# A change to a kernel

A Trainium2 kernel in Tile. Each change is traced through the code before it is run; then its result is given, and at the end why.

## The inputs

From the reference program:

~~~python
D_MODEL = 1024
BATCH = 1
SEQ = 256
DEPTH = 2
GRID_W = 64
CTX_LEN = 256
EPS = 1e-6
N_Q_HEADS = 8
N_KV_HEADS = 2
HEAD_DIM = 64
Q_PER_KV = N_Q_HEADS // N_KV_HEADS
ATTN_WIDTH = N_Q_HEADS * HEAD_DIM
KV_WIDTH = N_KV_HEADS * HEAD_DIM
Q_BLOCK = 128
ROPE_THETA = 10000.0
POOL_WINDOWS = (2, 4, 8, 16)
POOL_GROUP = 128
POOL_WIDTH = POOL_GROUP * len(POOL_WINDOWS)
SG_GROUPS = 4
SG_GROUP_WIDTH = 128
SG_CHUNK = 128
SG_WIDTH = SG_GROUPS * SG_GROUP_WIDTH
CONV_WIDTH = 512
CONV_K = 3
EVEN_IN = ATTN_WIDTH + 2 * KV_WIDTH + POOL_WIDTH
ODD_IN = 2 * SG_WIDTH + 3 * CONV_WIDTH
MIX_WIDTH = ATTN_WIDTH + POOL_WIDTH
N_GROUPS = 4
EXPERTS_PER_GROUP = 4
N_EXPERTS = N_GROUPS * EXPERTS_PER_GROUP
TOP_K = 2
D_EXPERT = 256
ROPE_THETA_2 = 500000.0
NEG_INF = -1e30
NORM_EPS = 1e-6
POS_OFFSET_MAX = 512
PARTIAL_ROT = HEAD_DIM // 4
N_BRANCH = 4
BRANCH_W = 4 * HEAD_DIM
D_FF = 4 * D_MODEL
MLA_HEADS = 4
MLA_NOPE = 64
MLA_ROPE = 32
MLA_V = 64
MLA_Q_LORA = 256
MLA_KV_LORA = 128
def setup_inputs(seed=0):
    out = dict(first_inputs(seed))
    for name, value in second_inputs(seed + 1).items():
        if name != "x":
            out[name + "_2"] = value
    return out
def setup_inputs(seed=0):
    import zlib
    import numpy as np
    out = dict(_drawn_inputs(seed))
    spreads = {}
    factors = {'q_gain': 6.211,
     'k_gain': 5.76,
     'sg_gain': 2.795,
     'router_g_b': 8.0,
     'router_e_b': 8.0,
     'norm1_g_2': 2.725,
     'mla_q_norm_g_2': 8.0,
     'mla_kv_norm_g_2': 8.0,
     'fox_f_bias_2': 3.177,
     'final_g_2': 2.725}
    for name, (base, spread) in spreads.items():
        noise = np.random.default_rng([zlib.crc32(name.encode()), seed]).standard_normal(out[name].shape)
        drawn = base * np.exp(spread * noise) if base else spread * noise
        out[name] = __import__('jax').numpy.asarray(drawn.astype(out[name].dtype))
    for name, factor in factors.items():
        out[name] = (out[name] * factor).astype(out[name].dtype)
    return out
~~~

## The kernel

This version passes the check below. Parts that the changes do not touch are left out, as marked.

~~~python
from contextlib import ExitStack
import numpy as np
import concourse.bass as bass
import concourse.tile as tile
from concourse import mybir
from concourse.bass import ds
from concourse._compat import with_exitstack
F32 = mybir.dt.float32
F32R = mybir.dt.float32r
BF16 = mybir.dt.bfloat16
I32 = mybir.dt.int32
AF = mybir.ActivationFunctionType
# ... lines 13 to 15 left out
D = 1024
S = 256
NK = 8
EPS = 1e-6
NEG = -1.0e30
CAP = 64
# ... lines 22 to 25 left out
CT = {}
def _lay(table, sizes):
    at = 0
    for name, n in sizes:
        table[name] = (at, n)
        at += n
    return at
NPF = _lay(PF, [("c", 8), ("cc", 8), ("mod_b0", 48), ("mod_b1", 48), ("n1g", 16), ("n2g", 16),
                ("pool_scale", 4), ("sg_gain", 4), ("conv", 12), ("n1g2", 16), ("n2g2", 16),
                ("fing", 8), ("qng", 4), ("kvng", 2)])
NPB = _lay(PB, [("qg", 64), ("kg", 64), ("sg_b", 512), ("rb0", 20), ("rb1", 20),
                ])
NCT = _lay(CT, [("ident", 128), ("ones", 128), ("tri", 512), ("inv", 56), ("cmask", 32),
                ("fb", 8)])
C1T = {}
NC1 = _lay(C1T, [("stri", 128), ("sel", 2), ("cos2d", 128), ("sin2d", 128), ("slot", 64), ("first", 4)])
NCB = 128 + 128 + 30 + 512
def build(tc, I, O, stop=None, probe=None):
    nc = tc.nc
    V, A, G, T = nc.vector, nc.scalar, nc.gpsimd, nc.tensor
    es = ExitStack()
    with es:
        const = es.enter_context(tc.tile_pool(name="const", bufs=1))
        ring = es.enter_context(tc.tile_pool(name="ring", bufs=4))
        stage = es.enter_context(tc.tile_pool(name="stage", bufs=1))
        psum = es.enter_context(tc.tile_pool(name="psum", bufs=1, space=PSUM))
        def acc(name="acc"):
            return psum.tile([128, 512], F32, name=name, tag="acc", bufs=2)
        def ops(name="ops"):
            return psum.tile([128, 512], F32, name=name, tag="O", bufs=1)
        def sps(name="sps"):
            return psum.tile([128, 512], F32, name=name, tag="S", bufs=3)
        def tps(name="tps"):
            return psum.tile([128, 512], F32, name=name, tag="T", bufs=2)
        def P(name, ap):
            if probe:
                probe(name, ap)
        cst = const.tile([128, NCT], F32, name="cst")
        pf = const.tile([128, NPF], F32, name="pf")
        cb = const.tile([128, NCB], BF16, name="cb")
# ... lines 66 to 72 stand in the diff
                return cst1[:, a:a + n]
            a, n = CT[name]
            return cst[:, a:a + n]
        def F(name):
            a, n = PF[name]
# ... lines 78 to 100 stand in the diff
        def chunk(name, j, n=2048):
            t = slot_tile()
            nc.sync.dma_start(t[:, :n], I[name][j])
            return t
        def split(src, hi, lo):
            A.copy(hi, src)
            V.tensor_sub(lo, src, hi.bitcast(F32))
        stages = [stage]
        sturn = [0]
        def chunk2(name, j, n=1024):
            t = chunk(name, j, 2 * n)
            out = []
            for i in range(2):
# ... lines 114 to 119 left out
                out.append((hi, lo))
# ... lines 121 to 125 left out
        def mm3(out, ws, xs, first, last, skip=False):
# ... lines 127 to 129 left out
        def pair(shape, name, pool, bufs=1):
            return (pool.tile(shape, F32R, name=name + "h", tag=name + "h", bufs=bufs),
                    pool.tile(shape, F32R, name=name + "l", tag=name + "l", bufs=bufs))
        def token_linear(name, j0, a, done, ncol=512, alloc=acc):
            blocks = (0, 1)
            pss = {b: alloc("tm") for b in blocks}
            nh = 2048 // ncol
            for k in range(NK):
                if k % nh == 0:
                    w = chunk2(name, j0 + k // nh)
                kk = k % nh
                ww = pick(w[kk // (nh // 2)], lambda z: z[:, ncol * (kk % (nh // 2)):ncol * (kk % (nh // 2)) + ncol])
                for b in blocks:
                    for n, aa in enumerate(a):
                        at = pick(aa, lambda z: z[:, k, 128 * b:128 * b + 128])
                        ps = pss[b][:, n * ncol:n * ncol + ncol]
                        first = k == 0 and n == 0
                        T.matmul(ps, at[0], ww[0], start=first, stop=False, skip_group_check=True)
                        T.matmul(ps, at[1], ww[0], start=False, stop=False, skip_group_check=True)
                        T.matmul(ps, at[0], ww[1], start=False, stop=k == NK - 1, skip_group_check=True)
            for b in blocks:
                done(b, pss[b])
        def feature_linear(name, j, a):
            w = chunk2(name, j)
            ps = acc("fm")
            for mm in range(2):
                for k in range(NK):
# ... lines 157 to 180 stand in the diff
                A.activation(out[0][:, k], f, AF.Identity, bias=shift[:, k:k + 1])
                V.scalar_tensor_tensor(out[1][:, k], f, shift[:, k:k + 1], out[0][:, k].bitcast(F32),
                                       op0=ALU.add, op1=ALU.subtract)
        cpad = c1.tile([128, NK, 32], F32, name="cpad")
        V.memset(cpad, 0.0)
        A.activation(cpad[:, :, 0], F("c"), AF.Silu)
        A.activation(cpad[:, :, 1], F("cc"), AF.Silu)
        mods = [c1.tile([128, 48, 2], F32, name=f"mod{i}") for i in range(2)]
        selm = C("sel")
        def mod_block(layer, j, small):
            ps = acc("mps")
            for h in range(2):
                w = chunk(f"mod{layer}", 2 * j + h).rearrange("p (k n) -> p k n", k=4)
                for k in range(4):
                    T.matmul(ps[32 * k:32 * k + 32, :], cpad[:, 4 * h + k, :], w[:, k, :],
                             start=(h == 0), stop=(h == 1), tile_position=(0, 32 * k))
            ms = small.tile([128, 512], F32, name="ms", tag="ms", bufs=2)
            A.copy(ms, ps)
            p2 = acc("m2")
            for q in range(4):
                T.matmul(p2[:, 2 * q:2 * q + 2], ms[:, 128 * q:128 * q + 128], selm,
                         start=True, stop=True)
            b = F(f"mod_b{layer}")[:, 4 * j:4 * j + 4]
            V.tensor_tensor(mods[layer][:, 4 * j:4 * j + 4, :],
                            p2[:, 0:8].rearrange("p (a b) -> p a b", b=2),
                            b.unsqueeze(2).to_broadcast([128, 4, 2]), op=ALU.add)
# ... lines 207 to 213 left out
        def moe(layer, a, work, between):
            small = work
# ... lines 216 to 227 left out
            for b in range(2):
                for q in range(2):
                    tp = tps("atp")
# ... lines 231 to 236 left out
            def t(n, name):
                return small.tile([128, 2, n], F32, name=name, tag=name)
# ... lines 239 to 242 left out
            first = C("first").unsqueeze(1).to_broadcast([128, 2, 4])
# ... lines 244 to 285 left out
            sel, cw = t(16, "sel"), t(16, "cw")
            og4 = og.unsqueeze(3).to_broadcast([128, 2, 4, 4])
            V.tensor_tensor(sel.rearrange("p b (g j) -> p b g j", g=4), og4,
                            sel4.unsqueeze(2).to_broadcast([128, 2, 4, 4]), op=ALU.mult)
            V.tensor_tensor(cw.rearrange("p b (g j) -> p b g j", g=4), og4,
                            w4.unsqueeze(2).to_broadcast([128, 2, 4, 4]), op=ALU.mult)
            rp = tps("rank")
            stri = C("stri")
            T.matmul(rp[:, 0:16], stri, sel[:, 0], start=True, stop=True)
            T.matmul(rp[:, 16:32], stri, sel[:, 1], start=True, stop=False)
            T.matmul(rp[:, 16:32], ones, sel[:, 0], start=False, stop=True)
            T.matmul(rp[:, 32:48], ones, sel[:, 0], start=True, stop=False)
            T.matmul(rp[:, 32:48], ones, sel[:, 1], start=False, stop=True)
            rk = t(16, "rk")
            cn = small.tile([128, 16], F32, name="cn", tag="cn")
            V.scalar_tensor_tensor(rk, sel, 1024.0, rp[:, 0:32].rearrange("p (b n) -> p b n", b=2),
                                   op0=ALU.mult, op1=ALU.add)
            V.tensor_scalar(rk, rk, -1024.0, None, op0=ALU.add)
            V.tensor_copy(cn, rp[:, 32:48])
            P(f"cw{layer}", cw)
# ... lines 306 to 322 stand in the diff
                    for i in range(per):
                        k = per * q + i
                        m = 0
                        for b in range(2):
                            for part in (ah, al):
                                T.matmul(gp_[:, w * i:w * i + w], part[:, b, 128 * k:128 * k + 128],
                                         oh[:, b].rearrange("p e s -> p (e s)"),
                                         start=(m == 0), stop=(m == 3))
                                m += 1
                    (A.copy if q % 2 else V.tensor_copy)(
                        xg[:, per * q:per * q + per].rearrange("p k s -> p (k s)"), gp_)
                return xg
            ys = [sps("y0"), sps("y1"), sps("y2"), tps("y3")]
            def experts(x_, s0, gus, dns, spread, first, last):
                gu = acc("gu")
# ... lines 338 to 346 left out
                sg = small.tile([128, 256], F32, name="sg", tag="sg", bufs=2)
# ... lines 348 to 350 left out
                tp = tps("htp")
# ... lines 352 to 374 left out
                for m in range(NK):
                    for n in range(2):
                        T.matmul(ys[m // 2][:, S * (m % 2):S * (m % 2) + S],
                                 yg[n][:, 128 * m:128 * m + 128], back,
                                 start=(first and m % 2 == 0 and n == 0), stop=last and n == 1,
                                 skip_group_check=True)
# ... lines 381 to 385 left out
            def prepare(q):
                oh, ow = slots(4, rk[:, :, 4 * q:4 * q + 4], cw[:, :, 4 * q:4 * q + 4])
                quarter[q] = gather(oh, 4), ow
            prepare(0)
            for pair_ in range(8):
# ... lines 391 to 393 left out
                xg, ow = quarter[q]
# ... lines 395 to 408 left out
            src, dst = cnt, ov2
            for sh in (1, 2, 4, 8):
                V.tensor_copy(dst[:, 0:sh], src[:, 0:sh])
                V.tensor_tensor(dst[:, sh:], src[:, sh:], src[:, 0:16 - sh], op=ALU.add)
                src, dst = dst, src
# ... lines 414 to 439 left out
            for b in range(2):
                V.tensor_tensor(rks[:, b], picked("pk", rk[:, b].unsqueeze(1).to_broadcast(blk3)), off,
                                op=ALU.add)
                V.tensor_copy(cws_[:, b], picked("pk", cw[:, b].unsqueeze(1).to_broadcast(blk3)))
            ints = small.tile([128, 9], I32, name="ints", tag="ints")
            V.tensor_copy(ints[:, 0:1], cum[:, 15:16])
            V.tensor_copy(ints[:, 1:9], eid)
            def overflow(i, first, last):
# ... lines 448 to 450 left out
                oh, ow = slots(2, rks[:, :, 2 * i:2 * i + 2], cws_[:, :, 2 * i:2 * i + 2])
                xo = gather(oh, 2)
                def dyn(name, idx):
                    t = slot_tile()
                    nc.sync.dma_start(t, I[name][idx].rearrange("o p n -> (o p) n"))
                    return t
                experts(xo, 0, lambda h, e: dyn(f"gu{layer}", ds(eids[e] * 2 + h, 1)),
                        lambda e: dyn(f"dn{layer}", ds(eids[e], 1)),
                        lambda b: ow[:, b].rearrange("p e s -> p (e s)"), first, last)
            over = nc.values_load_multi_w_load_instructions(ints[0:1, 0:1], min_val=0, max_val=8)[1][0]
            with tc.If(over > 0):
                ys = [sps("y0"), sps("y1"), sps("y2"), tps("y3")]
                overflow(0, True, True)
                collect()
                with tc.If(over > 2):
                    ys = [sps("y0"), sps("y1"), sps("y2"), tps("y3")]
                    for i in range(1, 4):
# ... lines 468 to 497 stand in the diff
                V.tensor_reduce(ss, sq, axis=AX.X, op=ALU.add)
# ... lines 499 to 529 stand in the diff
                tp = tps("qtp")
                for j in range(4):
                    T.transpose(tp[:, 128 * j:128 * j + 128],
                                qr[:, b, 2 * j:2 * j + 2].rearrange("p h d -> p (h d)"), ident)
                (A.copy if b else V.tensor_copy)(qT[:, :, 128 * b:128 * b + 128],
# ... lines 535 to 544 stand in the diff
                        T.matmul(sp, qT[64 * g:64 * g + 64, j, 128 * b:128 * b + 128],
                                 kT[64 * g:64 * g + 64, :], start=True, stop=True)
                        mx = wk.tile([128, 3], F32, name="mx", tag="mx", bufs=4)
                        V.tensor_reduce(mx[:, 0:1], sp, axis=AX.X, op=ALU.max)
                        V.tensor_scalar(mx[:, 0:1], mx[:, 0:1], -0.125, None, op0=ALU.mult)
                        pr = wk.tile([128, 512], F32, name="p0", tag="p0", bufs=3)
                        A.activation(pr, sp, AF.Exp, bias=mx[:, 0:1], scale=0.125,
                                     accum_out=mx[:, 1:2])
                        V.reciprocal(mx[:, 2:3], mx[:, 1:2])
                        V.tensor_scalar(pr, pr, mx[:, 2:3], None, op0=ALU.mult)
# ... lines 555 to 588 stand in the diff
                    m = 2 * cj + mm
                    residual(m, ps[:, S * mm:S * mm + S], mods[0][:, 16 + m:17 + m, 0])
        P("h1", xT)
# ... lines 592 to 598 stand in the diff
        if stop == "m0":
            b1.close()
            return
# ... lines 602 to 608 stand in the diff
            sq = wk.tile([128, 8, 128], F32, name="vsq")
            A.activation(sq, vf, AF.Square)
            ss = wk.tile([128, 8], F32, name="vss")
            V.tensor_reduce(ss, sq, axis=AX.X, op=ALU.add)
            A.activation(ss, ss, AF.Sqrt, bias=epst, scale=1.0 / 128)
            V.reciprocal(ss, ss)
            V.tensor_tensor(vf, vf, ss.unsqueeze(2).to_broadcast([128, 8, 128]), op=ALU.mult)
            sgw = wk.tile([128, 4, 128], F32, name="sgw")
            nc.scalar.dma_start(sgw, I["sg_w"])
            sT = wk.tile([128, 4, S], F32, name="sT")
            for g in range(4):
                ps = tps("sgp")
                for b in range(2):
                    T.matmul(ps[:, 128 * b:128 * b + 128], vt[:, b, g], sgw[:, g], start=True, stop=True)
                V.scalar_tensor_tensor(
                    sT[:, g].rearrange("p (b t) -> p b t", b=2),
                    ps[:, :S].rearrange("p (b t) -> p b t", b=2), F("sg_gain")[:, g:g + 1],
                    B("sg_b")[:, 128 * g:128 * g + 128].unsqueeze(1).to_broadcast([128, 2, 128]),
                    op0=ALU.mult, op1=ALU.add)
            mix = pair([128, NK, S], "mix", wk)
# ... lines 629 to 631 left out
            cv = F("conv")
            for part in range(4):
                for cj in range(2):
# ... lines 635 to 637 left out
                    if part in (0, 3):
# ... lines 639 to 641 left out
                        split(f, mix[0][:, o:o + 2], mix[1][:, o:o + 2])
                    elif part == 1:
                        A.copy(hx[:, two], pv)
                    else:
                        V.tensor_tensor(z[:, two], pv, hx[:, two], op=ALU.mult)
                        for m in (2 * cj, 2 * cj + 1):
                            A.activation(zc[:, m], z[:, m], AF.Copy, scale=cv[:, 4 + m:5 + m])
                            V.scalar_tensor_tensor(zc[:, m, 1:S], z[:, m, 0:S - 1], cv[:, m:m + 1],
# ... lines 650 to 656 stand in the diff
                for mm in range(2):
                    m = 2 * cj + mm
                    residual(m, ps[:, S * mm:S * mm + S], mods[1][:, 16 + m:17 + m, 0])
# ... lines 660 to 674 stand in the diff
    V, A, G, T = nc.vector, nc.scalar, nc.gpsimd, nc.tensor
    const, ring, xT = E["const"], E["ring"], E["xT"]
    acc, sps, tps, ops, P, C, F = (E[n] for n in ("acc", "sps", "tps", "ops", "P", "C", "F"))
    ident, identb, causal, cmpm, hsel = (E[n] for n in ("ident", "identb", "causal", "cmpm", "hsel"))
    rms, split, pick, tile_of, mm3, pair = (E[n] for n in ("rms", "split", "pick", "tile_of", "mm3", "pair"))
    chunk2, token_linear, feature_linear = E["chunk2"], E["token_linear"], E["feature_linear"]
    with ExitStack() as es:
        wk = es.enter_context(tc.tile_pool(name="b2", bufs=1))
# ... lines 683 to 685 left out
        nc.scalar.dma_start(posi, I["pos"])
        V.tensor_copy(posf, posi)
        V.tensor_tensor(ang, C("inv").rearrange("p (b n) -> p b n", b=2),
                        posf.unsqueeze(2).to_broadcast([128, 2, 28]), op=ALU.mult)
# ... lines 690 to 711 left out
        def gained(gain):
            hi, lo = pair([128, NK, S], "act", wk)
            for k in range(NK):
                g = gain[:, k:k + 1]
                A.activation(hi[:, k], xT[:, k], AF.Copy, scale=g)
                V.scalar_tensor_tensor(lo[:, k], xT[:, k], g, hi[:, k].bitcast(F32), op0=ALU.mult,
# ... lines 718 to 726 stand in the diff
        stage_b = es.enter_context(tc.tile_pool(name="stage_b", bufs=1))
        E["stages"].append(stage_b)
        fxp = wk.tile([128, 2, 96], F32, name="fxp")
        G.memset(fxp, 0.0)
# ... lines 731 to 746 stand in the diff
                else:
                    V.tensor_scalar(out, ps, rt[:, b:b + 1], None, op0=ALU.mult)
            zr = at.tile([128, 2, 1088], F32, name="zr", tag="zr")
            zv = at.tile([128, 2, 536], F32, name="zv", tag="zv")
# ... lines 751 to 758 left out
            for j in range(3):
                token_linear(f"tm{l}", 2 * j, (a,), tm_done(j), alloc=sps if j == 1 else acc)
            w = chunk2(f"tr{l}", 0, 352)
            for b in range(2):
                ps = sps("tm")
# ... lines 764 to 770 left out
            def rope(x, nh, a0, half):
# ... lines 772 to 774 left out
                s_ = sinT[:, :, a0:a0 + half].unsqueeze(2).to_broadcast(shape)
# ... lines 776 to 784 left out
            kr = at.tile([128, 2, 32], F32, name="kr", tag="kr")
# ... lines 786 to 802 left out
            for b in range(2):
# ... lines 804 to 808 left out
                tp = tps("qit")
                for i in range(3):
                    src = z[:, 768 + 128 * i:896 + 128 * i] if i < 2 else dup4.rearrange("p a d -> p (a d)")
                    T.transpose(tp[:, 128 * i:128 * i + 128], src, ident)
                A.copy(qiT[:, :, 128 * b:128 * b + 128], tp[:, 0:384].rearrange("p (i t) -> p i t", i=3))
                for q in range(2):
                    tp = tps("qkt")
                    for i in range(4):
                        src = dup[:, i].rearrange("p a d -> p (a d)") if q else z[:, 128 * i:128 * i + 128]
# ... lines 818 to 823 left out
            A.activation(gate, zv[:, :, 512:524], AF.Tanh, scale=0.5)
# ... lines 825 to 827 left out
            V.tensor_tensor(fx, zv[:, :, 524:528],
                            C("fb")[:, 4 * l:4 * l + 4].unsqueeze(1).to_broadcast([128, 2, 4]), op=ALU.add)
            V.scalar_tensor_tensor(fy, fx, -1.0, fx, op0=ALU.mult, op1=ALU.min)
            A.activation(fy, fy, AF.Exp)
            A.activation(fy, fy, AF.Ln, bias=1.0)
            V.tensor_scalar(fx, fx, 0.0, None, op0=ALU.min)
            V.tensor_tensor(fxp.rearrange("p b (c h) -> p b c h", c=3)[:, :, :, 0:4],
                            fx.unsqueeze(2).to_broadcast([128, 2, 3, 4]),
                            fy.unsqueeze(2).to_broadcast([128, 2, 3, 4]), op=ALU.subtract)
            cps = tps("cum")
# ... lines 838 to 841 left out
            A.copy(c3, cps[0:96, :S])
            V.tensor_tensor(cr, cps[0:96, :S], c3, op=ALU.subtract)
            A.copy(c3[32:64], cr[32:64])
            A.copy(c3[64:96], cr[64:96])
            V.tensor_tensor(cr[64:96], cr[64:96], c3[64:96], op=ALU.subtract)
# ... lines 847 to 854 stand in the diff
            small_norm(ckv, 1, F("kvng")[:, l:l + 1])
            wu = ring.tile([128, 2048], F32, name="w", tag="w")
            nc.sync.dma_start(wu[:, :1280], I[f"mla{l}"])
# ... lines 858 to 860 left out
            for b in range(2):
                ps = acc("uq")
# ... lines 863 to 865 left out
                A.activation(mq[:, b].rearrange("p h d -> p (h d)"), ps[:, :384], AF.Copy, scale=96.0 ** -0.5)
                ps = sps("ukv")
# ... lines 868 to 870 left out
                A.copy(mv[:, b].rearrange(HD, d=64), pv[:, :, 64:128])
                G.tensor_copy(mk[:, b, :, 64:96], kr[:, b].unsqueeze(1).to_broadcast([128, 4, 32]))
# ... lines 873 to 875 left out
            for b in range(2):
                for src, dst, eng in ((mq[:, b], mqT, V.tensor_copy), (mk[:, b], mkT, A.copy)):
                    tp = tps("mqt")
# ... lines 879 to 882 left out
            for b in range(2):
                nk = 128 * (b + 1)
                dst = sc[:, 0:128] if b == 0 else sc[:, 128:384]
# ... lines 886 to 905 left out
            def best(b):
                s0, s1 = (0, 128) if b == 0 else (128, 384)
                src = sc[:, s0:s1]
                for r in range(8):
# ... lines 910 to 912 left out
                    src = scw[:, s0:s1]
# ... lines 914 to 959 left out
            flip = [0]
            def attend(score, vals, po, mask=None, gates=None, guard=False, first=True, last=True):
# ... lines 962 to 965 left out
                for g in range(2):
                    if mask is None:
                        for c0 in (0, 256):
                            T.matmul(sp[g][:, c0:c0 + 128], identb, causal, start=False, stop=c0 > 0,
                                     skip_group_check=True)
# ... lines 971 to 987 left out
                for g in range(2):
# ... lines 989 to 995 left out
                    tp = tps("ptp")
# ... lines 997 to 1061 left out
            tp = tps("cpt")
# ... lines 1063 to 1094 left out
            for n in (2, 1, 0, 3):
                gts = []
                for q in range(4):
# ... lines 1098 to 1100 left out
                    gts.append(gt)
                w = chunk2(f"wb{l}", n)
                for q in range(4):
                    ps = acc("lf")
# ... lines 1105 to 1113 left out
            mx2 = pair([128, NK, S], "act", wk)
            for q in range(4):
                z = mixs[q].rearrange("p (m t) -> p m t", m=2)
                hi, lo = pick(mx2, lambda z: z[:, 2 * q:2 * q + 2])
                A.activation(hi, z, AF.Copy, scale=0.5)
                V.scalar_tensor_tensor(lo, z, 0.5, hi.bitcast(F32), op0=ALU.mult, op1=ALU.subtract)
            for cj in range(4):
                ps = feature_linear(f"wo{l}", cj, mx2)
                V.tensor_tensor(xT[:, 2 * cj:2 * cj + 2].rearrange("p m t -> p (m t)"), ps,
                                xT[:, 2 * cj:2 * cj + 2].rearrange("p m t -> p (m t)"), op=ALU.add)
            P(f"xa{l}", xT)
            ph.close()
# ... lines 1126 to 1132 stand in the diff
            def up(cj):
                ps = feature_linear(f"up{l}", cj, a)
                hr = ml.tile([128, 2, S], F32, name="hr", tag="hr", bufs=2)
                hf = hr.rearrange("p m t -> p (m t)")
                A.activation(hf, ps, AF.Relu)
                V.tensor_tensor(hf, hf, hf, op=ALU.mult)
                hid[cj] = pair([128, 2, S], "hid", ml, bufs=2)
                split(hr, hid[cj][0], hid[cj][1])
            def down(cj):
                w = chunk2(f"dw{l}", cj)
                hp = hid.pop(cj)
# ... lines 1144 to 1155 left out
            for q in range(4):
                xs = xT[:, 2 * q:2 * q + 2].rearrange("p m t -> p (m t)")
                dr = ml.tile([128, 2, S], F32, name="dr", tag="dr", bufs=2)
                V.tensor_tensor(dr, dn[q].rearrange("p (m t) -> p m t", m=2),
                                r2.unsqueeze(1).to_broadcast([128, 2, S]), op=ALU.mult)
# ... lines 1161 to 1167 stand in the diff
def host_layout(inp):
    f = lambda n: np.ascontiguousarray(np.asarray(inp[n]))
    W = {}
    def stat(w):
# ... lines 1172 to 1184 left out
    pb = np.zeros((128, NPB), np.float32)
    def put(t, table, name, v):
        at, n = table[name]
        t[:, at:at + n] = v
    mod_b = f("mod_b")
    conv = f("conv_w")[0][:, 0]
    for name, v in (("c", fm(f("c"))), ("cc", fm(f("c_ctx"))), ("mod_b0", fm(mod_b[0])),
                    ("mod_b1", fm(mod_b[1])), ("n1g", fm(f("norm1_g"))), ("n2g", fm(f("norm2_g"))),
# ... lines 1193 to 1197 left out
    qg, kg = f("q_gain")[0], f("k_gain")[0]
# ... lines 1199 to 1203 left out
    xT = lambda x: x[0].T.reshape(NK, 128, S).transpose(1, 0, 2)
# ... lines 1205 to 1222 left out
    ow = f("odd_w_in")[0]
# ... lines 1224 to 1236 left out
    fmc = np.concatenate([FOX + r(0, 256), FOX + r(256, 512), MLA + r(0, 256)])
    uq, ukv = f("mla_w_uq_2"), f("mla_w_ukv_2")
    for l in range(2):
# ... lines 1240 to 1245 left out
        W[f"mla{l}"] = np.concatenate([kcols(uq[l]), ukv[l]], 1)
        cw = f("nsa_cmp_w_2")[l].reshape(2, 16, 128, 64)
        ck = cw[0].transpose(1, 0, 2)
        W[f"cmpk{l}"] = np.concatenate([ck, ck], 2).reshape(128, 2048)
# ... lines 1250 to 1256 left out
    c1 = np.zeros((128, NC1), np.float32)
    p, q = r(128)[:, None], r(128)[None, :]
    put(c, CT, "ident", p == q)
    put(c, CT, "ones", 1.0)
    t = r(S)[None, :]
    put(c, CT, "tri", np.concatenate([(p <= t), (p + 128 <= t)], 1))
    put(c1, C1T, "stri", p < q)
    put(c1, C1T, "sel", np.concatenate([p % 32 == 0, p % 32 == 1], 1))
    inv = (10000.0 ** (-np.arange(0, 32, 2, dtype=np.float32) / np.float32(32))).astype(np.float32)
    cs, sn = [], []
    for b in range(2):
        tok = b * 128 + r(128)
        row = (tok // 64).astype(np.float32)[:, None] * inv
        col = (tok % 64).astype(np.float32)[:, None] * inv
        row, col = row.astype(np.float64), col.astype(np.float64)
        cs.append(np.concatenate([np.cos(row), np.cos(row), np.cos(col), np.cos(col)], 1))
        sn.append(np.concatenate([-np.sin(row), np.sin(row), -np.sin(col), np.sin(col)], 1))
    put(c1, C1T, "cos2d", np.concatenate(cs, 1))
    put(c1, C1T, "sin2d", np.concatenate(sn, 1))
    band = np.zeros((S, 4, S), np.float32)
    for g, wd in enumerate((2, 4, 8, 16)):
        for tt in range(S):
            lo, hi = max(tt - wd // 2, 0), min(tt + wd - wd // 2, S)
            band[lo:hi, g, tt] = 1.0 / (hi - lo)
            band[tt, g, tt] -= 1.0
    W["band"] = band.reshape(2, 128, 4, S).transpose(1, 2, 0, 3)
    put(c1, C1T, "slot", np.broadcast_to(r(CAP)[None], (128, CAP)))
    th = np.float32(500000.0)
    fr = lambda n: (th ** (-np.arange(0, n, 2, dtype=np.float32) / np.float32(n))).astype(np.float32)
    put(c, CT, "inv", np.tile(np.concatenate([fr(16), fr(32), fr(8)]), 2)[None])
    put(c1, C1T, "first", np.array([4.0, 3.0, 2.0, 1.0])[None])
    cm = np.concatenate([(16 * r(15)[None] + 31 <= p + 128 * b) for b in range(2)], 1)
    cmask = np.zeros((128, 32), np.float32)
    cmask[:, :30] = cm
    put(c, CT, "cmask", cmask)
# ... lines 1292 to 1298 left out
def kernel(**inputs):
# ... lines 1300 to 1303 left out
    I = {n: nc.dram_tensor(n, a.shape, mybir.dt.from_np(a.dtype), kind="ExternalInput").ap()
# ... lines 1305 to 1310 left out
~~~

## The check

Each version is built for the chip and then run in the instruction-level simulator with its race detector on. The run must end, and the outputs must be finite and agree with the reference within bounds. A version can fail by a data race, a semaphore race, a deadlock, NaN or inf, wrong values, a read of memory that it has not written, or a refusal by the build. The simulator fills memory that was never written with NaN and refuses most reads of bytes that still belong to an earlier tile. Tile gives a tile its slot at its first write; tiles of one tag take their slots in the order in which the code first writes them, while other ready work may be reordered; a deadlock over slots is found when the kernel is built. The race detector takes semaphore waits and drains, with what follows from them, as order. Queue order serves between TensorE's matmuls and transposes, except in the row-tile case below; on another engine it does not order a compute instruction's write after an earlier compute instruction's read, whatever the distance. It also counts as data races, when nothing orders them, two engines on one PSUM bank and 32-partition quadrant, reads included; two matmuls from different row tiles of one tiling mode into one bank and quadrant; and two Pool instructions in which different Q7 cores both read or both write the same 16 partitions, the cores being counted from each operand's start partition. A wait on an engine's compute instruction covers its earlier compute instructions. Most reads of SBUF or PSUM bytes last written under another tensor's name are refused, padding included.

## Change 1, to the kernel above

~~~diff
--- before.py
+++ after.py
@@ -66,7 +66,6 @@
         xT = const.tile([128, NK, S], F32, name="xT")
         nc.scalar.dma_start(pf, I["pf"])
         nc.scalar.dma_start(cst, I["cst"])
-        nc.scalar.dma_start(xT, I["xT"])
         def C(name):
             if name in C1T:
                 a, n = C1T[name]
@@ -78,23 +77,18 @@
             return pf[:, a:a + n]
         b1 = ExitStack()
         c1 = b1.enter_context(tc.tile_pool(name="c1", bufs=1))
-        ring_b = b1.enter_context(tc.tile_pool(name="ring_b", bufs=4))
+        ring_b = b1.enter_context(tc.tile_pool(name="ring_b", bufs=6))
         pb = c1.tile([128, NPB], F32, name="pb")
         cst1 = c1.tile([128, NC1], F32, name="cst1")
-        nc.scalar.dma_start(pb, I["pb"])
-        nc.scalar.dma_start(cst1, I["cst1"])
         def B(name):
             a, n = PB[name]
             return pb[:, a:a + n]
         ident, ones = C("ident"), C("ones")
         epst = const.tile([128, 1], F32, name="epst")
         V.memset(epst, EPS)
-        cbf = c1.tile([128, NCB], F32, name="cbf")
-        nc.scalar.dma_start(cbf, I["cbf"])
-        G.tensor_copy(cb, cbf)
         identb, causal, cmpm, hsel = cb[:, 0:128], cb[:, 128:256], cb[:, 256:286], cb[:, 286:798]
         turn = [0]
-        rings = [ring, ring_b]
+        rings = [ring, ring_b, ring, ring_b, ring_b]
         def slot_tile():
             turn[0] = (turn[0] + 1) % len(rings)
             return rings[turn[0]].tile([128, 2048], F32, name="w", tag="w")
@@ -157,24 +151,34 @@
                     mm3(ps[:, S * mm:S * mm + S], tile_of(w[mm], k), pick(a, lambda z: z[:, k]),
                         k == 0, k == NK - 1)
             return ps
-        def rms(x, nk, out, small, dim):
+        def rms(x, nk, small, dim, after=None):
             ps = tps("nps")
+            tb = small.tile([128, 1], F32, name="tb", tag="tb", bufs=2)
+            A.activation(tb, x[:, 0, 0:1], AF.Sqrt)
             for k in range(nk):
                 sq = small.tile([128, S], F32, name="sq", tag="sq", bufs=3)
                 A.activation(sq, x[:, k], AF.Square)
-                T.matmul(ps[:, :S], ones, sq, start=(k == 0), stop=(k == nk - 1))
-            A.activation(out, ps[:, :S], AF.Sqrt, bias=epst, scale=1.0 / dim)
-            V.reciprocal(out, out)
+                for b in range(2):
+                    T.matmul(ps[:, b:b + 1], sq[:, 128 * b:128 * b + 128], ones[:, 0:1],
+                             start=(k == 0 and b == 0), stop=(k == nk - 1), skip_group_check=True)
+            rc = small.tile([128, 2], F32, name="rc", tag="rc", bufs=2)
+            A.activation(rc, ps[:, 0:2], AF.Sqrt, bias=epst, scale=1.0 / dim)
+            if after:
+                A.activation(tb, rc[:, 0:1], after)
+            V.reciprocal(rc, rc)
+            dg = small.tile([128, S], F32, name="dg", tag="dg")
+            for b in range(2):
+                V.tensor_scalar(dg[:, 128 * b:128 * b + 128], ident, rc[:, b:b + 1], None, op0=ALU.mult)
+            rb = tps("rb")
+            T.matmul(rb[:, :S], ones, dg, start=True, stop=True)
+            return rc, rb[:, :S]
         def modulate(x, gain, shift, out, small):
-            r = small.tile([128, S], F32, name="rstd", tag="rstd", bufs=2)
-            rms(x, NK, r, small, D)
+            _, r = rms(x, NK, small, D, after=AF.Exp)
             for k in range(NK):
                 V.scalar_tensor_tensor(out[:, k], x[:, k], gain[:, k:k + 1], r,
                                        op0=ALU.mult, op1=ALU.mult)
                 A.activation(out[:, k], out[:, k], AF.Identity, bias=shift[:, k:k + 1])
-        def modulate2(x, gain, shift, out, small):
-            r = small.tile([128, S], F32, name="rstd", tag="rstd", bufs=2)
-            rms(x, NK, r, small, D)
+        def modulate2(x, r, gain, shift, out, small):
             for k in range(NK):
                 f = small.tile([128, S], F32, name="nf", tag="nf", bufs=2)
                 V.scalar_tensor_tensor(f, x[:, k], gain[:, k:k + 1], r, op0=ALU.mult, op1=ALU.mult)
@@ -306,17 +310,19 @@
             between()
             def slots(n, ranks, weights):
                 shape = [128, n, CAP]
-                oh = small.tile([128, 2, n, CAP], F32R, name="oh", tag=f"oh{n}", bufs=2)
-                ow = small.tile([128, 2, n, CAP], F32, name="ow", tag=f"ow{n}", bufs=2)
+                oh = small.tile([128, 2, n, CAP], F32R, name="oh", tag="oh", bufs=2)
+                ow = small.tile([128, 2, n, CAP], F32, name="ow", tag="ow", bufs=2)
                 for b in range(2):
                     V.tensor_tensor(oh[:, b], C("slot").unsqueeze(1).to_broadcast(shape),
                                     ranks[:, b].unsqueeze(2).to_broadcast(shape), op=ALU.is_equal)
                     V.tensor_tensor(ow[:, b], oh[:, b].bitcast(F32),
                                     weights[:, b].unsqueeze(2).to_broadcast(shape), op=ALU.mult)
                 return oh, ow
+            flip = [0]
             def gather(oh, n):
                 w = n * CAP
-                xg = small.tile([128, NK, w], F32, name="xg", tag=f"xg{n}", bufs=2 if n == 4 else 1)
+                flip[0] ^= 1
+                xg = small.tile([128, NK, w], F32, name="xg", tag="xg" if flip[0] else "a")
                 per = 512 // w
                 for q in range(NK // per):
                     gp_ = (ops if q % 2 else acc)("gps")
@@ -468,30 +474,20 @@
                         overflow(i, i == 1, i == 3)
                     collect()
         with tc.tile_pool(name="l0", bufs=1) as wk:
-            ctxT = wk.tile([128, NK, S], F32, name="ctxT", tag="band")
-            nc.scalar.dma_start(ctxT, I["ctxT"])
+            n1 = F("n1g")
+            nc.scalar.dma_start(xT, I["xT"])
+            _, rx = rms(xT, NK, wk, D)
             for j in range(4):
                 mod_block(0, j, wk)
-            n1 = F("n1g")
             G0 = mod_gain(0, 1, 0, n1[:, 0:8], "G0")
             G0c = mod_gain(0, 1, 1, n1[:, 0:8], "G0c")
-            ac = pair([128, NK, S], "mix", wk)
-            modulate2(ctxT, G0c, mods[0][:, 0:8, 1], ac, wk)
             a = pair([128, NK, S], "a", wk)
-            modulate2(xT, G0, mods[0][:, 0:8, 0], a, wk)
-            kc = wk.tile([128, 2, 2, 64], F32, name="kc")
-            qk = wk.tile([128, 2, 10, 64], F32, name="qk")
+            modulate2(xT, rx, G0, mods[0][:, 0:8, 0], a, wk)
+            qq = wk.tile([128, 2, 8, 64], F32, name="qq", tag="qq")
+            kk = wk.tile([128, 4, 2, 64], F32, name="kk", tag="kk")
             va = wk.tile([128, 4, 128], F32, name="va")
             pt = wk.tile([128, 2, 512], F32, name="pt")
-            def kv_done(b, ps):
-                for n, dst in ((0, kc[:, b]), (1, qk[:, b, 8:10])):
-                    V.tensor_copy(dst, ps[:, 256 * n:256 * n + 128].rearrange("p (h d) -> p h d", d=64))
-                    A.copy(va[:, 2 * n + b], ps[:, 256 * n + 128:256 * n + 256])
-            token_linear("ein_kv", 0, (ac, a), kv_done, ncol=256)
-            token_linear("ein_q", 0, (a,), lambda b, ps: V.tensor_copy(
-                qk[:, b, 0:8], ps.rearrange("p (h d) -> p h d", d=64)), alloc=sps)
-            token_linear("ein_p", 0, (a,), lambda b, ps: A.copy(pt[:, b], ps))
-            def head_rms(x, n, tag):
+            def head_rms(x, n, gain, tag):
                 sq = wk.tile([128, n, 64], F32, name="hsq" + tag, tag="hsq" + tag)
                 A.activation(sq, x, AF.Square)
                 ss = wk.tile([128, n], F32, name="hss" + tag)
@@ -499,31 +495,47 @@
                 A.activation(ss, ss, AF.Sqrt, bias=epst, scale=1.0 / 64)
                 V.reciprocal(ss, ss)
                 V.tensor_tensor(x, x, ss.unsqueeze(2).to_broadcast([128, n, 64]), op=ALU.mult)
-            kcf = kc.rearrange("p b h d -> p (b h) d")
-            head_rms(kcf, 4, "c")
-            V.tensor_tensor(kcf, kcf, B("kg").unsqueeze(1).to_broadcast([128, 4, 64]), op=ALU.mult)
-            head_rms(qk.rearrange("p b h d -> p (b h) d"), 20, "q")
-            V.tensor_tensor(qk[:, :, 0:8].rearrange("p b h d -> p b h d"), qk[:, :, 0:8],
-                            B("qg").unsqueeze(1).unsqueeze(1).to_broadcast([128, 2, 8, 64]), op=ALU.mult)
-            V.tensor_tensor(qk[:, :, 8:10], qk[:, :, 8:10],
-                            B("kg").unsqueeze(1).unsqueeze(1).to_broadcast([128, 2, 2, 64]), op=ALU.mult)
-            qr = wk.tile([128, 2, 10, 64], F32, name="qr")
-            tmp = wk.tile([128, 2, 10, 64], F32, name="rtmp", tag="hsqq")
-            for b in range(2):
+                V.tensor_tensor(x, x, gain.unsqueeze(1).to_broadcast([128, n, 64]), op=ALU.mult)
+            def rope2d(out, x, n, b, tag):
+                tmp = wk.tile([128, n, 64], F32, name="rtmp" + tag, tag="hsq" + tag)
                 def rs(z):
                     return z.rearrange("p h (r s i) -> p h r s i", r=2, s=2)
                 cs_ = C("cos2d")[:, 64 * b:64 * b + 64].unsqueeze(1)
                 sn_ = rs(C("sin2d")[:, 64 * b:64 * b + 64].unsqueeze(1))
-                V.tensor_tensor(qr[:, b], qk[:, b], cs_.to_broadcast([128, 10, 64]), op=ALU.mult)
+                V.tensor_tensor(out, x, cs_.to_broadcast([128, n, 64]), op=ALU.mult)
                 for s_ in range(2):
-                    V.tensor_tensor(rs(tmp[:, b])[:, :, :, s_], rs(qk[:, b])[:, :, :, 1 - s_],
-                                    sn_[:, :, :, s_].to_broadcast([128, 10, 2, 16]), op=ALU.mult)
-                V.tensor_tensor(qr[:, b], qr[:, b], tmp[:, b], op=ALU.add)
+                    V.tensor_tensor(rs(tmp)[:, :, :, s_], rs(x)[:, :, :, 1 - s_],
+                                    sn_[:, :, :, s_].to_broadcast([128, n, 2, 16]), op=ALU.mult)
+                V.tensor_tensor(out, out, tmp, op=ALU.add)
+            token_linear("ein_q", 0, (a,), lambda b, ps: V.tensor_copy(
+                qq[:, b], ps.rearrange("p (h d) -> p h d", d=64)), alloc=sps)
+            ctxT = wk.tile([128, NK, S], F32, name="ctxT", tag="band")
+            nc.sync.dma_start(ctxT, I["ctxT"])
+            nc.sync.dma_start(pb, I["pb"])
+            nc.sync.dma_start(cst1, I["cst1"])
+            _, rctx = rms(ctxT, NK, wk, D)
+            ac = pair([128, NK, S], "mix", wk)
+            modulate2(ctxT, rctx, G0c, mods[0][:, 0:8, 1], ac, wk)
+            head_rms(qq.rearrange("p b h d -> p (b h) d"), 16, B("qg"), "q")
+            qr = wk.tile([128, 2, 8, 64], F32, name="qr")
+            for b in range(2):
+                rope2d(qr[:, b], qq[:, b], 8, b, "q")
+            def kv_done(b, ps):
+                for n in range(2):
+                    V.tensor_copy(kk[:, 2 * n + b],
+                                  ps[:, 256 * n:256 * n + 128].rearrange("p (h d) -> p h d", d=64))
+                    A.copy(va[:, 2 * n + b], ps[:, 256 * n + 128:256 * n + 256])
+            token_linear("ein_kv", 0, (ac, a), kv_done, ncol=256)
+            head_rms(kk.rearrange("p b h d -> p (b h) d"), 8, B("kg"), "k")
+            kr = wk.tile([128, 2, 2, 64], F32, name="kr")
+            for b in range(2):
+                rope2d(kr[:, b], kk[:, 2 + b], 2, b, "k")
+            token_linear("ein_p", 0, (a,), lambda b, ps: A.copy(pt[:, b], ps))
             qT = wk.tile([128, 4, S], F32, name="qT")
             kT = wk.tile([128, 512], F32, name="kT")
             tp = tps("ktp")
             for b in range(4):
-                src = kc[:, b] if b < 2 else qr[:, b - 2, 8:10]
+                src = kk[:, b] if b < 2 else kr[:, b - 2]
                 T.transpose(tp[:, 128 * b:128 * b + 128], src.rearrange("p h d -> p (h d)"), ident)
             V.tensor_copy(kT, tp)
             for b in range(2):
@@ -535,10 +547,29 @@
                                                  tp.rearrange("p (j t) -> p j t", j=4))
             P("qT", qT)
             P("kT", kT)
-            mix = pair([128, NK, S], "mix", wk)
+            mix = pair([128, NK, S], "a", wk)
+            band = wk.tile([128, 4, 2, S], F32, name="band", tag="band")
+            nc.scalar.dma_start(band, I["band"])
+            pw = wk.tile([128, 4, 128], F32, name="pw")
+            nc.scalar.dma_start(pw, I["pool_w"])
+            pd = wk.tile([128, 4, S], F32, name="pd", tag="qq")
+            for g in range(4):
+                ps = acc("pdp")
+                for b in range(2):
+                    T.matmul(ps[:, :S], pt[:, b, 128 * g:128 * g + 128], band[:, g, b], start=(b == 0),
+                             stop=(b == 1))
+                V.tensor_copy(pd[:, g], ps[:, :S])
+                ps = acc("pwp")
+                T.matmul(ps[:, :S], pw[:, g], pd[:, g], start=True, stop=True)
+                psc = F("pool_scale")[:, g:g + 1]
+                A.activation(mix[0][:, 4 + g], ps[:, :S], AF.Copy, scale=psc)
+                V.scalar_tensor_tensor(mix[1][:, 4 + g], ps[:, :S], psc, mix[0][:, 4 + g].bitcast(F32),
+                                       op0=ALU.mult, op1=ALU.subtract)
             for j in range(4):
+                for i in range(2):
+                    mod_block(0, 4 + 2 * j + i, wk)
                 op_ = ops("o0")
-                pts = []
+                ptj = wk.tile([128, 2, 4, S], F32, name="p0T", tag="mixh" if j % 2 else "mixl")
                 for b in range(2):
                     for g in range(2):
                         sp = sps("s0")
@@ -555,34 +586,16 @@
                         tp = tps("p0t")
                         for q in range(4):
                             T.transpose(tp[:, 128 * q:128 * q + 128], pr[:, 128 * q:128 * q + 128], ident)
-                        if b == 0:
-                            pts.append(wk.tile([128, 4, S], F32, name="p0T", tag="p0T", bufs=2))
-                        (A.copy if g else V.tensor_copy)(pts[g][:, :, 128 * b:128 * b + 128],
+                        (A.copy if g else V.tensor_copy)(ptj[:, g, :, 128 * b:128 * b + 128],
                                                          tp.rearrange("p (q t) -> p q t", q=4))
                 for q in range(4):
                     for g in range(2):
-                        T.matmul(op_[64 * g:64 * g + 64, :S], va[:, q, 64 * g:64 * g + 64], pts[g][:, q],
+                        T.matmul(op_[64 * g:64 * g + 64, :S], va[:, q, 64 * g:64 * g + 64], ptj[:, g, q],
                                  start=(q == 0), stop=(q == 3), tile_position=(0, 64 * g))
                 split(op_[:, :S], mix[0][:, j], mix[1][:, j])
-            band = wk.tile([128, 4, 2, S], F32, name="band", tag="band")
-            nc.scalar.dma_start(band, I["band"])
-            pw = wk.tile([128, 4, 128], F32, name="pw")
-            nc.scalar.dma_start(pw, I["pool_w"])
-            pd = wk.tile([128, 4, S], F32, name="pd")
-            for g in range(4):
-                ps = acc("pdp")
-                for b in range(2):
-                    T.matmul(ps[:, :S], pt[:, b, 128 * g:128 * g + 128], band[:, g, b], start=(b == 0),
-                             stop=(b == 1))
-                V.tensor_copy(pd[:, g], ps[:, :S])
-                ps = acc("pwp")
-                T.matmul(ps[:, :S], pw[:, g], pd[:, g], start=True, stop=True)
-                psc = F("pool_scale")[:, g:g + 1]
-                A.activation(mix[0][:, 4 + g], ps[:, :S], AF.Copy, scale=psc)
-                V.scalar_tensor_tensor(mix[1][:, 4 + g], ps[:, :S], psc, mix[0][:, 4 + g].bitcast(F32),
-                                       op0=ALU.mult, op1=ALU.subtract)
-            for j in range(4, 12):
-                mod_block(0, j, wk)
+            cbf = wk.tile([128, NCB], F32, name="cbf", tag="qT")
+            nc.sync.dma_start(cbf, I["cbf"])
+            G.tensor_copy(cb, cbf)
             for cj in range(4):
                 ps = feature_linear("eout", cj, mix)
                 for mm in range(2):
@@ -592,7 +605,7 @@
         n2 = F("n2g")
         with tc.tile_pool(name="m0", bufs=1) as wk:
             G20 = mod_gain(0, 4, 0, n2[:, 0:8], "G20")
-            a = wk.tile([128, NK, S], F32, name="a")
+            a = wk.tile([128, NK, S], F32, name="a", tag="a")
             modulate(xT, G20, mods[0][:, 24:32, 0], a, wk)
             moe(0, a, wk, lambda: [mod_block(1, j, wk) for j in range(4)])
         P("h2", xT)
@@ -602,7 +615,8 @@
         with tc.tile_pool(name="l1", bufs=1) as wk:
             G1 = mod_gain(1, 1, 0, n1[:, 8:16], "G1")
             a = pair([128, NK, S], "a", wk)
-            modulate2(xT, G1, mods[1][:, 0:8, 0], a, wk)
+            _, rx = rms(xT, NK, wk, D)
+            modulate2(xT, rx, G1, mods[1][:, 0:8, 0], a, wk)
             vt = wk.tile([128, 2, 4, 128], F32, name="vt")
             token_linear("oin_v", 0, (a,), lambda b, ps: A.copy(vt[:, b], ps.rearrange("p (g c) -> p g c", g=4)))
             vf = vt.rearrange("p b g c -> p (b g) c")
@@ -650,7 +664,7 @@
                                                    zc[:, m, 1:S], op0=ALU.mult, op1=ALU.add)
                             V.scalar_tensor_tensor(zc[:, m, 0:S - 1], z[:, m, 1:S], cv[:, 8 + m:9 + m],
                                                    zc[:, m, 0:S - 1], op0=ALU.mult, op1=ALU.add)
-            for j in range(4, 12):
+            for j in range(4, 10):
                 mod_block(1, j, wk)
             for cj in range(4):
                 ps = feature_linear("oout", cj, mix)
@@ -660,15 +674,15 @@
         P("h3", xT)
         with tc.tile_pool(name="m1", bufs=1) as wk:
             G21 = mod_gain(1, 4, 0, n2[:, 8:16], "G21")
-            a = wk.tile([128, NK, S], F32, name="a")
+            a = wk.tile([128, NK, S], F32, name="a", tag="a")
             modulate(xT, G21, mods[1][:, 24:32, 0], a, wk)
-            moe(1, a, wk, lambda: None)
+            moe(1, a, wk, lambda: [mod_block(1, j, wk) for j in (10, 11)])
         P("h4", xT)
         if stop == "m1":
             b1.close()
             return
         b1.close()
-        rings.pop()
+        rings[:] = [ring]
         block2(tc, I, O, locals())
 def block2(tc, I, O, E):
     nc = tc.nc
@@ -718,9 +732,10 @@
                                        op1=ALU.subtract)
             return hi, lo
         def row_scale():
+            rc, rb = rms(xT, NK, wk, D)
             r = wk.tile([128, S], F32, name="rstd", tag="rstd", bufs=2)
-            rms(xT, NK, r, wk, D)
-            return r
+            A.copy(r, rb)
+            return rc, r
         tri = C("tri").rearrange("p (b t) -> p b t", b=2)
         HD = "p (h d) -> p h d"
         HB = "p b (h d) -> p b h d"
@@ -731,16 +746,10 @@
         for l in range(2):
             g1_ = F("n1g2")[:, 8 * l:8 * l + 8]
             a = gained(g1_)
-            r1 = row_scale()
+            rt, r1 = row_scale()
             oT = pair([128, 8, S], "oT", wk)
             ph = ExitStack()
             at = ph.enter_context(tc.tile_pool(name=f"at{l}", bufs=1))
-            tp = tps("rtp")
-            rt = at.tile([128, 2], F32, name="rt", tag="rt")
-            for b in range(2):
-                T.transpose(tp[:, 128 * b:128 * b + 128], r1[:, 128 * b:128 * b + 128], ident)
-            for b in range(2):
-                V.tensor_copy(rt[:, b:b + 1], tp[:, 128 * b:128 * b + 1])
             def scaled(out, ps, b, eng):
                 if eng is A:
                     A.activation(out, ps, AF.Copy, scale=rt[:, b:b + 1])
@@ -847,8 +856,7 @@
             A.copy(c3[64:96], cr[64:96])
             iw = zv[:, :, 528:536]
             def small_norm(x, nk, gain):
-                r = at.tile([128, S], F32, name="rsm", tag="rsm")
-                rms(x, nk, r, at, 128 * nk)
+                _, r = rms(x, nk, wk, 128 * nk)
                 for k in range(nk):
                     V.scalar_tensor_tensor(x[:, k], x[:, k], gain[:, k:k + 1], r, op0=ALU.mult, op1=ALU.mult)
             small_norm(cq, 2, F("qng")[:, 2 * l:2 * l + 2])
@@ -1126,7 +1134,7 @@
             ph = ExitStack()
             ml = ph.enter_context(tc.tile_pool(name=f"ml{l}", bufs=1))
             a = gained(F("n2g2")[:, 8 * l:8 * l + 8])
-            r2 = row_scale()
+            _, r2 = row_scale()
             V.tensor_tensor(r2, r2, r2, op=ALU.mult)
             dn = [sps("d0"), sps("d1"), sps("d2"), tps("d3")]
             hid = {}
@@ -1161,7 +1169,7 @@
                 V.tensor_tensor(xs, xs, dr.rearrange("p m t -> p (m t)"), op=ALU.add)
             ph.close()
             P(f"xb{l}", xT)
-        r = row_scale()
+        _, r = rms(xT, NK, wk, D)
         for k in range(NK):
             V.scalar_tensor_tensor(xT[:, k], xT[:, k], F("fing")[:, k:k + 1], r, op0=ALU.mult, op1=ALU.mult)
             nc.sync.dma_start(O["out"][k], xT[:, k])
~~~

### Trace

1. The hunks in order.
 - Top: the early loads of `xT`, `pb`, `cst1` and `cbf` go; `ring_b` goes from 4 to 6 bufs; `rings` becomes a five-entry turn.
 - `rms`: sums go to two PSUM columns, with new tiles `tb`, `rc`, `dg` and a second T-tag tile `rb`. It returns `rc` and a PSUM view. `modulate2` takes `r`.
 - `moe`: tags `oh`, `ow` are shared; `xg` alternates tags "xg" and "a".
 - l0: `xT` is loaded here; q comes before the context; `ctxT`, `pb`, `cst1` load on sync after `ein_q`; `qk`/`kc` become `qq`/`kk`/`kr`.
 - l0 attention: `mix` takes tags ah/al, pooling moves ahead, mod blocks go inside the j loop, `ptj` takes tags mixh/mixl, and `cbf` takes tag "qT".
 - m0/l1/m1: `a` is tagged; layer 1 blocks 10 and 11 move into `between`.
 - block2: `row_scale` returns `rc` and an SBUF copy; `rt` comes from `rc`; `small_norm` and the final norm read PSUM.

2. Ring turn. `turn[0] = (turn[0] + 1) % len(rings)` starts at 1, giving ring_b, ring, ring_b, ring_b, ring, and repeats. Over ten chunks `ring` takes 4 and `ring_b` takes 6, matching their bufs. `rings[:] = [ring]` then leaves length 1, and the modulo gives 0 whatever `turn` held. Growth is 2 × 8 KiB, while the `cbf` slot in c1 (798 × 4 = 3192 bytes) and others shrink; the full total cannot be formed from the printed lines.

3. `rms` accumulation. At k=0, b=0 `start` is true, and the PSUM page of the Trainium skill says this clears the whole bank's bits for the quadrants written. At k=0, b=1 `start` is false, column 1's bit is clear, and the matmul overwrites. From k=1 to k=7 both columns accumulate. Column b holds token 128*b+p's sum of squares on partition p. `dg` puts `rc` on the diagonal, and `ones` as stationary broadcasts it along all partitions, so `rb[p, t]` is the reciprocal norm of token t. This matches the removed result.

4. PSUM operands. `V.scalar_tensor_tensor(f, x[:, k], gain..., r, ...)` has one PSUM tensor input, and the pointer scalar does not count, so the limit of one PSUM input holds. `rx` stays in a T-tag bank across four mod blocks, which use `acc("mps")` and `acc("m2")`, another tag. No T tile in the printed lines between competes for more than the two slots.

5. The `tb` line: `A.activation(tb, x[:, 0, 0:1], AF.Sqrt)`. Can the input be negative? `x` is the residual stream, signed, so some partitions give the square root of a negative number. `tb` is overwritten or dropped and no printed instruction reads it. Whether an unread NaN is rejected is not shown by the code, so this stays an open risk, not a settled failure.

6. Moved loads: who writes each before its first read?
 - `xT`: `nc.scalar.dma_start(xT, I["xT"])` stands directly before `rms(xT, NK, wk, D)`. Closed.
 - `pb`: the first printed read is `B("qg")` in `head_rms`, after `nc.sync.dma_start(pb, I["pb"])`. Closed.
 - `cbf`/`cb`: the printed uses of `identb` and `causal` are in block2, after the copy in l0. 3192 bytes fit the qT slot of 4096. Closed as far as printed.
 - `cst1`: needs its own step.

7. `cst1`. The readers go through `C(name)`, where `if name in C1T:` leads to `return cst1[:, a:a + n]`. `C1T` lists `("stri", 128), ("sel", 2), ("cos2d", 128)...`. `CT` has no "sel". So `selm = C("sel")` is `cst1[:, 128:130]`.
 The reader is in `mod_block`: `T.matmul(p2[:, 2 * q:2 * q + 2], ms[:, 128 * q:128 * q + 128], selm, start=True, stop=True)`.
 The order in l0 is now: load `xT`; `rms`; `for j in range(4): mod_block(0, j, wk)`; `mod_gain` twice; `modulate2`; `token_linear("ein_q", ...)`; the `ctxT` load; the `pb` load; and only then `nc.sync.dma_start(cst1, I["cst1"])`.
 At j=0, q=0 the matmul reads columns 128 and 129 of `cst1`, and no earlier instruction has written them. The former load at the top, `nc.scalar.dma_start(cst1, I["cst1"])`, is deleted and no other printed line fills the tile.

8. Could ordering repair this? Dependencies follow the traced order: the later DMA is a write after a read, so it must wait for the sixteen selector matmuls (four blocks times q=0..3). It cannot be moved ahead of them. The tile gets its slot only at that first write, so the reads name a tile that has neither contents nor slot. If the read runs, it meets NaN fill, which enters `p2`, then `mods[0]`, G0 and every later value. The fault holds on every schedule.

9. Remaining places, briefly.
 - `xg`: four prepares alternate xg, a, xg, a, so two live buffers remain as before. Both n=4 tiles are 8 × 256 × 4 = 8 KiB, the size of `a`. The `atp` transposes read `a` before the first gather.
 - `ptj`: [2, 4, 256] fp32 is 8 KiB, equal to the mixh and mixl slots. `ac`, their earlier holder, was last read in `ein_kv`. Closed.
 - `mix` in tags ah/al is written after `ein_p`, the last reader of `a`.
 - `pd` in tag "qq" is 4 KiB, equal to `qq`, whose last reader is `rope2d`.
 - m1's `between` fills blocks 10 and 11 (columns 40 to 47), while G21 and the shift need columns 24 to 39, from blocks 6 to 9. The l1 loop `range(4, 10)` covers these.
 - Layer 0 gate columns 16 to 23 come from blocks 4 and 5, done at j=0 of the attention loop.
 - `rt` is `rc`, [128, 2] with token on partition, the same layout the removed transposes built.

10. Weighing. The certain fault is step 7: `selm` is a slice of `cst1`, read by the first mod block before the load that the change moved behind `ein_q`. The NaN in `tb` is possible but nothing reads it. NaN in `mods` would be only a consequence of the unwritten read, which is itself the thing refused. The forecast is a read of never-written memory.

Verdict before the run: it reads memory that it has not written, or goes out of bounds (chance of passing: 4 in 100).

### Result

The version was refused by the build.

~~~text
AssertionError: Valid range for Sqrt on the Scalar Engine is [0.0, 3.32306998946229e35], got -0.9063372
~~~

## Trying a fix

Step 5: `tb`'s `AF.Sqrt` takes signed `x[:, 0, 0:1]`; got -0.9063372, below 0.0. The unread result still needs a legal input: `epst`, set to `EPS`, suits every `rms` call. Step 7's separate fault needs `cst1` loaded before `mod_block`.

~~~diff
--- before.py
+++ after.py
@@ -155,5 +155,5 @@
             ps = tps("nps")
             tb = small.tile([128, 1], F32, name="tb", tag="tb", bufs=2)
-            A.activation(tb, x[:, 0, 0:1], AF.Sqrt)
+            A.activation(tb, epst, AF.Sqrt)
             for k in range(nk):
                 sq = small.tile([128, S], F32, name="sq", tag="sq", bufs=3)
@@ -477,4 +477,5 @@
             n1 = F("n1g")
             nc.scalar.dma_start(xT, I["xT"])
+            nc.sync.dma_start(cst1, I["cst1"])
             _, rx = rms(xT, NK, wk, D)
             for j in range(4):
@@ -513,5 +514,4 @@
             nc.sync.dma_start(ctxT, I["ctxT"])
             nc.sync.dma_start(pb, I["pb"])
-            nc.sync.dma_start(cst1, I["cst1"])
             _, rctx = rms(ctxT, NK, wk, D)
             ac = pair([128, NK, S], "mix", wk)
~~~

`epst` is [128, 1], written by `V.memset` and always 1e-6, so the early square root is legal in every call. `cst1` is now written before `selm` is read. No tile grows. The main risk is a fault hidden so far, in left-out lines. The failed run got as far as data values, which speaks against a deadlock over slots. Chance of passing: 77 in 100.

The patched version passed the check.

The pass confirms that the Sqrt domain fault is gone; the patched version was not run on a chip. The patch cures the fault. It gives up the late `cst1` load and the dependence of `tb`'s first write on `x`. The `cst1` move was not tested alone. That load could equally stand directly before the `mod_block` loop.

## Why change 1 failed

The ScalarE page of the Trainium skill gives `out = func(scale * in + bias)`. The added line prints neither scale nor bias, so the signed entries reached the function as they were, and the message gives 0.0 as the lower end of the valid range for Sqrt. Before the change, the square root in `rms` took only a scaled sum of squares plus `epst`, and `cst1` was loaded at the top, before every reader. A tile must be written before a plain matmul reads it, as the one in `mod_block` reads `cst1` here.

On a chip. The selector matmuls would read `cst1` before its load, so `mods[0]` would be formed from whatever those bytes hold. The build refuses this version, so no program exists and nothing reaches a chip.

The trace in hindsight. Step 5 quoted the guilty line and saw that a signed `x` gives square roots of negative numbers. It then asked only whether an unread NaN matters, and left the point as "an open risk". It judged by the result in `tb`, not by the input to Sqrt.

Step 10 then put step 7 first, although `_, rx = rms(xT, NK, wk, D)` is printed before `for j in range(4):` and `mod_block(0, j, wk)`. The message reports the line of step 5, not the unwritten read that step 10 forecast, so step 5 should have led.

Step 7's fault, `selm` read from `cst1` before its load, is sound on the printed code, but no run showed it by itself. The patched version mends it together with the line of step 5.

To carry over. When a change adds an activation or gives one a new input, check that input after scale and bias against the function's domain, for signed data above all. An input outside the domain counts as a fault even where nobody reads the output.
